# Two transformer layers, then a recurrent linear-attention layer with a 32-expert feed-forward

A Trainium2 kernel in raw Bass, and a series of changes to it. Each change is traced through the code, then its result is given.

The kernel builds four instruction lists, `sp`, `act`, `dve` and `pe`, and emits each one on its own engine. `Queue.wait` adds a semaphore wait unless `seen` already covers it, and `Queue.do` raises the queue's own semaphore by 1; `act` and `dve` have depth 1, so each operation waits for the one before it. Weights arrive through `load_chunk` into slots of `RG`, or also of `BIG` when `wide`, and a slot is loaded again only after the `rel` count raised by its last matmul. PSUM banks are handed out by `take`, and `fr(b)` gives the token of the last reader of a bank. Small parameters sit in `SM1`, which is filled from `sm1` for the first two layers and from `sm2` afterwards.

## The inputs

The reference program's inputs, by name, type and shape:

~~~text
x: float32 [1, 256, 1024]
c: float32 [1, 1024]
ctx: float32 [1, 256, 1024]
c_ctx: float32 [1024]
w_ada: float32 [2, 1024, 6144]
b_ada: float32 [2, 6144]
g_pre_mix: float32 [2, 1024]
w_in: float32 [2, 1024, 1536]
sink: float32 [2, 8]
w_sgu: float32 [2, 4, 128, 128]
b_sgu: float32 [2, 4, 128]
g_sgu: float32 [2, 4, 64]
g_mix: float32 [2, 1024]
w_out: float32 [2, 1024, 1024]
g_post_mix: float32 [2, 1024]
g_pre_ff: float32 [2, 1024]
w_ff1: float32 [2, 1024, 4096]
w_ff2: float32 [2, 4096, 1024]
g_post_ff: float32 [2, 1024]
p_2: float32 [1, 1, 256, 256]
w_in_2: float32 [1, 1024, 7184]
conv_w_2: float32 [1, 4, 1024]
conv_b_2: float32 [1, 1024]
lru_w_r_2: float32 [1, 8, 128, 128]
lru_b_r_2: float32 [1, 1024]
lru_w_i_2: float32 [1, 8, 128, 128]
lru_b_i_2: float32 [1, 1024]
lru_lambda_2: float32 [1, 1024]
gla_w_gate_2: float32 [1, 16, 512]
gla_b_gate_2: float32 [1, 512]
gla_norm_g_2: float32 [1, 256]
w_out_2: float32 [1, 1024, 1024]
ln1_g_2: float32 [1, 1024]
ln1_b_2: float32 [1, 1024]
w_router_2: float32 [1, 1024, 32]
b_router_2: float32 [1, 32]
w_up_2: float32 [1, 32, 1024, 2048]
b_up_2: float32 [1, 32, 2048]
w_down_2: float32 [1, 32, 1024, 1024]
b_down_2: float32 [1, 32, 1024]
ln2_g_2: float32 [1, 1024]
ln2_b_2: float32 [1, 1024]
w_ple_2: float32 [1, 256, 1024]
w_ple_gate_2: float32 [1, 1024, 1024]
b_ple_gate_2: float32 [1, 1024]
~~~

## The kernel

This version passes the check below. Parts that the changes do not touch are left out, as marked.

~~~python
import math
from contextlib import ExitStack
import numpy as np
import concourse.bass as bass
from concourse import mybir
from concourse.alu_op_type import AluOpType as ALU
F32 = mybir.dt.float32
ACT = mybir.ActivationFunctionType
AX = mybir.AxisListType
NEXP = 32
RING = 6
CW = 4096
def smalls(depth=2):
    one = [("cc", 16), ("ident", 128), ("ropec", 256), ("ropes", 256), ("rot", 128),
           ("bd", 256), ("dftc", 512), ("dfts", 512), ("band", 512)]
    for l in range(depth):
        one += [(f"b_ada{l}", 48), (f"g_pre_mix{l}", 8), (f"g_mix{l}", 8), (f"g_post_mix{l}", 8),
                (f"g_pre_ff{l}", 8), (f"g_post_ff{l}", 8), (f"sink{l}", 16), (f"b_sgu{l}", 256),
                (f"g_sgu{l}", 256), (f"w_sgu{l}", 512)]
    two = [("lev", 1024), ("conv_w", 32), ("conv_b", 8), ("lru_b_r", 8), ("lru_b_i", 8), ("lam", 8),
           ("gla_b", 4), ("gla_g", 2), ("ln1_g", 8), ("ln1_b", 8), ("ln2_g", 8), ("ln2_b", 8),
           ("b_ple", 8), ("b_router", 32), ("b_up", 512), ("w_router", 256), ("w_glr", 128),
           ("w_gate", 512), ("lru_w_r", 1024), ("lru_w_i", 1024), ("p", 512), ("w_ple", 2048)]
    out = []
    for fields in (one, two):
# ... lines 26 to 31 left out
class Queue:
    def __init__(self, name, sem, depth=None):
        self.name = name
        self.sem, self.n, self.items, self.seen, self.depth = sem, 0, [], {}, depth
    def wait(self, *toks):
        for t in toks:
            if t is None:
                continue
            if isinstance(t, list):
                self.wait(*t)
                continue
            s, v = t
            if self.seen.get(s.name, 0) < v:
                self.seen[s.name] = v
                self.items.append(lambda e, s=s, v=v: e.wait_ge(s, v))
    def do(self, fn, *toks):
        self.wait(*toks)
        if self.depth and self.n >= self.depth:
            self.wait((self.sem, self.n + 1 - self.depth))
        self.n += 1
        sem = self.sem
        self.items.append(lambda e: fn(e).then_inc(sem, 1))
        return (self.sem, self.n)
    def quiet(self, fn, *toks):
        self.wait(*toks)
        self.items.append(fn)
    def run(self, e):
        self.regs = [e.alloc_register(f"{self.name}_f{i}") for i in range(NEXP)]
        self.over = e.alloc_register(f"{self.name}_over")
        self.emit(e, self.items)
# ... lines 62 to 72 left out
    def __init__(self, sem):
        self.sem, self.n = sem, 0
def build(nc, A, out):
    (T1, W1), (T2, W2) = smalls()
    ctx = ExitStack()
    with ctx:
        def sb(name, w, p=128):
            return ctx.enter_context(nc.sbuf_tensor(name, [p, w], F32))
        def sem(name):
            return ctx.enter_context(nc.semaphore(name))
        SM1 = sb("SM1", max(W1, W2 + 0))
        XS_ = sb("XS", 4096)
        HN_ = sb("HN", 4096)
        CAT_ = sb("CAT", 4096)
        BIG = sb("BIG", 16384)
        RG = sb("RG", 3 * CW)
        STAT = sb("STAT", 512 * 3)
        MISC = sb("MISC", 1100)
        HOLD = sb("HOLD", 1024)
        SILK = SM1[:, W1:W1 + 256]
        MODT = sb("MODT", 96 * 2 + 16 * 6)
        BD = sb("BDN", 1024, 32)
        PS = ctx.enter_context(nc.psum_tensor("PS", [128, 4096], F32))
        banks = [PS[:, 512 * i:512 * i + 512] for i in range(8)]
        pe, act, dve = Queue("pe", sem("s_pe")), Queue("act", sem("s_act"), 1), Queue("dve", sem("s_dve"), 1)
        sp = Queue("sp", sem("s_sp"))
        rel = Counter(sem("s_rel"))
        s_slot = [sem(f"s_slot{i}") for i in range(RING)]
        s_sm = sem("s_sm")
        s_sm2 = sem("s_sm2")
        s_in = sem("s_in")
        s_sm3 = sem("s_sm3")
        FLAG = ctx.enter_context(nc.sbuf_tensor("FLAG", [1, 40], mybir.dt.int32))
        s_out = sem("s_out")
        def view(t, off, *dims):
            w = int(np.prod(dims))
            a = t[:, off:off + w]
            if len(dims) == 2:
                a = a.rearrange("p (a b) -> p a b", a=dims[0])
            elif len(dims) == 3:
                a = a.rearrange("p (a b c) -> p a b c", a=dims[0], b=dims[1])
            return a
        def s1(n, *dims):
            o, w = T1[n]
            return view(SM1, o, *(dims or (w,)))
        def s2(n, *dims):
            o, w = T2[n]
            return view(SM1, o, *(dims or (w,)))
        def mm(bank_ap, pairs, *waits, start=True, stop=True, last=None, check=True):
            n = len(pairs)
            tok = None
            pe.wait(*waits)
            for i, (l, r) in enumerate(pairs):
                st, sp_ = start and i == 0, stop and i == n - 1
                def f(e, l=l, r=r, st=st, sp_=sp_):
                    return e.matmul(bank_ap, l, r, start=st, stop=sp_, skip_group_check=not check)
                if i < n - 1:
                    pe.quiet(f)
                elif last is not None:
                    last.n += 1
                    pe.quiet(lambda e, f=f: f(e).then_inc(last.sem, 1))
                    tok = (last.sem, last.n)
                else:
                    tok = pe.do(f)
            return tok
# ... lines 138 to 141 left out
        def take():
            while True:
                b = pool[turn[0] % len(pool)]
                turn[0] += 1
                if b not in opened or free[b] is not wait_of[b]:
                    opened.add(b)
                    wait_of[b] = free[b] = ("open", free[b])
                    return b
        def takes(n):
            while True:
                b = pool[turn[0] % len(pool)]
                if b % n == 0 and all(x not in opened or free[x] is not wait_of[x] for x in range(b, b + n)):
                    return [take() for _ in range(n)]
                turn[0] += 1
        wait_of = [None] * 8
        def fr(b):
            return free[b][1] if isinstance(free[b], tuple) and free[b][0] == "open" else free[b]
# ... lines 159 to 161 left out
        def ring(s):
            if s < 3:
                return RG[:, s * CW:(s + 1) * CW]
            return BIG[:, (s - 3) * CW:(s - 2) * CW]
        def load_chunk(src, wide=False, extra=(), at=None):
            s = min((x for x in range(RING if wide else 3) if x not in held), key=lambda x: slot_rel[x][0])
            n, tok = slot_rel[s]
            if n == 1 << 30:
                sp.wait(*extra)
            sp.wait(tok)
            slot_cnt[s] += 16
            sp.quiet(lambda e: e.dma_start(ring(s), src).then_inc(s_slot[s], 16))
            if at is None:
                held.add(s)
            else:
                slot_rel[s] = (at, (rel.sem, at))
            return s, (s_slot[s], slot_cnt[s])
        class Last:
            def __init__(self, tk):
                self.s = [x.name for x in s_slot].index(tk[0].name)
                self.sem = rel.sem
            @property
            def n(self):
                return rel.n
            @n.setter
            def n(self, v):
                rel.n = v
                held.discard(self.s)
                slot_rel[self.s] = (v, (rel.sem, v))
        sp.quiet(lambda e: e.dma_start(SM1[:, 0:W1], A["sm1"]).then_inc(s_sm, 16))
        sp.quiet(lambda e: e.dma_start(XS_[:, :], A["xs"]).then_inc(s_in, 16))
        t_sm, t_in = (s_sm, 16), (s_in, 16)
        XS = XS_[:, :].rearrange("p (k t) -> p k t", k=8)
        HN = HN_[:, :].rearrange("p (k t) -> p k t", k=8)
        CAT = CAT_[:, :].rearrange("p (k t) -> p k t", k=8)
        ones = MISC[:, 0:128]
        epsb = MISC[:, 128:129]
        o512, o256 = MISC[:, 130:258], MISC[:, 258:386]
        onet = MISC[:, 386:642]
        MX, DN, ES, NM, RD = (MISC[:, 642 + 4 * i:646 + 4 * i] for i in range(5))
        SV = MISC[:, 662:1100]
        t_c = []
        t_c.append(dve.do(lambda e: e.memset(ones, 1.0 / 1024)))
        t_c.append(dve.do(lambda e: e.memset(o512, 1.0 / 512)))
        t_c.append(dve.do(lambda e: e.memset(o256, 1.0 / 256)))
        t_c.append(dve.do(lambda e: e.memset(onet, 1.0)))
        t_const = t_c[-1]
        SILP = HOLD[:, 0:256].rearrange("p (k s) -> p k s", s=32)
        ROW = view(SM1, W1 + 256, 2, 512)
        t = dve.do(lambda e: e.memset(HOLD[:, 0:256], 0.0))
        t_sil = act.do(lambda e: e.activation(SILP[:, :, 0:2], s1("cc", 8, 2), ACT.Silu), t_sm, t)
        t_sil = act.do(lambda e: e.activation(SILK, HOLD[:, 0:256], ACT.Copy), t_sil)
        row_free = [None, None]
        n_ada = [0]
        def mod(l):
            return MODT[:, 96 * l:96 * l + 96].rearrange("p (j s) -> p j s", s=2)
        def ada(l, c):
            s, tk = load_chunk(A[f"w_ada{l}"][c])
            w = ring(s).rearrange("p (k n) -> p k n", k=8)
            b = take()
            pe.wait(t_sil, tk, fr(b))
            for k in range(8):
                g = k % 4
                f = (lambda e, k=k, g=g, b=b, w=w: e.matmul(banks[b][32 * g:32 * g + 32, :],
                                                            SILK[:, 32 * k:32 * k + 32],
                                                            w[:, k, :], start=k < 4, stop=k >= 4))
                if k < 7:
                    pe.quiet(f)
                else:
                    Last(tk).n += 1
                    pe.quiet(lambda e, f=f: f(e).then_inc(rel.sem, 1))
            q = n_ada[0] % 2
            n_ada[0] += 1
            t = act.do(lambda e: e.activation(ROW[:, q, :], banks[b][:, :], ACT.Copy), (rel.sem, rel.n), row_free[q])
            free[b] = t
            b2 = take()
            pe.wait(t, fr(b2))
            for j in range(4):
                f = lambda e, j=j: e.transpose(banks[b2][:, 128 * j:128 * j + 128], ROW[:, q, 128 * j:128 * j + 128], s1("ident"))
                tok = pe.do(f) if j == 3 else pe.quiet(f)
            row_free[q] = tok
            dst = mod(l)[:, 4 * c:4 * c + 4, :]
            bias = s1(f"b_ada{l}")[:, 4 * c:4 * c + 4].rearrange("p (j o) -> p j o", o=1).broadcast_to([128, 4, 2])
            part = banks[b2][:, :].rearrange("p (j g s) -> p j g s", j=4, g=4)
            sums = MODT[:, 192:200].rearrange("p (j s) -> p j s", s=2)
            t = dve.do(lambda e: e.tensor_reduce(sums, part[:, :, :, 0:2].rearrange("p j g s -> p j s g"), AX.X, ALU.add), tok)
            free[b2] = t
            return dve.do(lambda e: e.tensor_tensor(dst, sums, bias, ALU.add), t)
        def coef(l, i):
            o = W1 + 1280 + 64 * l + 16 * i
            return SM1[:, o:o + 16].rearrange("p (k s) -> p k s", s=2)
        def gain(l, i, part, g, plus, tok):
            gv = s1(f"{g}{l}").rearrange("p (k o) -> p k o", o=1).broadcast_to([128, 8, 2])
            m = mod(l)[:, 8 * part:8 * part + 8, :]
            return dve.do(lambda e: e.scalar_tensor_tensor(coef(l, i), m, plus, gv, ALU.add, ALU.mult), tok)
        def rstd(bank, T, slot, tok, eps, s=0):
            r = STAT[:, 768 * s + 256 * slot:768 * s + 256 * slot + T]
            me = HOLD[:, 256 * s:256 * s + T]
# ... lines 260 to 282 left out
        def finish(g):
            while True:
                try:
                    next(g)
                except StopIteration as e:
                    return e.value
        def own(t, s):
            return t[:, :, 256 * s:256 * s + 256]
        def prenorm(l, s, toks, ca, part_sh, tok_c, hn_free, eps=1e-6):
            X, N = own(XS, s), own(HN, s)
# ... lines 293 to 302 left out
        def post(l, s, Y, toks, cg, tok_c):
            X = own(XS, s)
            b, tk = yield from meansq(Y, own(HN, s), range(8), 256, ones, toks)
            r, tr = yield from rstd(b, 256, 0, tk, 1e-6, s)
            outt = []
# ... lines 308 to 312 left out
        FFH = view(BIG, 0, 32, 256)
        Q = view(BIG, 8192, 4, 256)
        KZ = view(BIG, 9216, 2, 512)
        V = view(BIG, 10240, 4, 128)
        PT = view(BIG, 10752, 2, 2, 512)
        YM = view(BIG, 10752, 8, 256)
        U = view(BIG, 12800, 2, 256)
        GV = view(BIG, 13312, 2, 256)
        FT = view(BIG, 13824, 2, 256)
        GF = view(BIG, 14336, 2, 2, 256)
        P = view(BIG, 12800, 2, 2, 512)
        TMPA = view(BIG, 15360, 256)
        KR = view(BIG, 15616, 256)
        TMPB = view(BIG, 15872, 512)
        def linear(w, cols, src, T, toks, tk, emit, last_rel):
            for n, c in enumerate(cols):
                b = take()
                tok = mm(banks[b][:, 0:T], [(w[:, k, c:c + 128], src[:, k, 0:T]) for k in range(8)],
                         tk, toks, fr(b), last=Last(tk) if last_rel and n == len(cols) - 1 else None)
                free[b] = emit(n, banks[b][:, 0:T], tok)
        def linears(*a):
            w, cols, src, T, toks, tk, emit, last_rel = a
            for n, c in enumerate(cols):
                linear(w, [c], src, T, toks, tk, lambda _, ps, tok, n=n: emit(n, ps, tok), last_rel and n == len(cols) - 1)
                yield 3.5
        def copy_to(dst, ps, tok, *w):
            return act.do(lambda e: e.activation(dst, ps, ACT.Copy), tok, *w)
        def wchunk(name, c, k=8):
            s, tk = load_chunk(A[name][c])
            return ring(s).rearrange("p (k n) -> p k n", k=k), tk
        ada_t = {}
        mixed = {"ym": None, "p": [None, None], "pt": [None, None], "q": None, "k": None}
        kv = {}
# ... lines 346 to 348 left out
        def keys_values(l, s, w, tk, hn, rel_last):
            N = own(HN, s)
            ks = slice(256 * s, 256 * s + 256)
            def e_k(n, ps, tok):
                if s == 0:
                    return copy_to(KR, ps, tok, mixed["k"])
                copy_to(KZ[0:64, 0, ks], ps[0:64, :], tok, mixed["kv"], t_kz)
                return copy_to(KZ[64:128, 1, ks], ps[64:128, :], tok)
# ... lines 357 to 380 left out
        def mix(l, s):
            N, C = own(HN, s), own(CAT, s)
# ... lines 383 to 388 left out
            def e_q(n, ps, tok):
                t = copy_to(Q[:, n, :], ps, tok, mixed["q"])
                tq.append(t)
                return t
# ... lines 393 to 396 left out
            def e_u(n, ps, tok):
                t = act.do(lambda e: e.activation(U[:, n, :], ps, ACT.Gelu_apprx_tanh), tok, mixed["p"])
                tu.append(t)
                return t
# ... lines 401 to 413 left out
            def e_f(n, ps, tok):
                t = copy_to(FT[:, n, :], ps, tok, mixed["p"])
                tf.append(t)
                return t
# ... lines 418 to 495 left out
            def small(i):
                par = i % 2
                return [x_[:, 2 * par:2 * par + 2] for x_ in (MX, DN, ES, NM, RD)]
# ... lines 499 to 527 left out
            def turned(i, pn):
                par = i % 2
                cp = []
                for hf in range(2):
# ... lines 532 to 537 left out
                    if hf:
                        t = act.do(lambda e, b=b: e.activation(PT[:, par, 1, 0:wd], banks[b][:, 0:wd], ACT.Copy), tok, ptr[par], mixed["pt"])
                    else:
                        t = dve.do(lambda e, b=b: e.tensor_copy(PT[:, par, 0, 0:wd], banks[b][:, 0:wd]), tok, ptr[par], mixed["pt"])
# ... lines 542 to 545 left out
            def values(i, j, qb, cp):
# ... lines 547 to 549 left out
                for kt in range(nk):
                    for hf in range(2):
                        vt = kt if s == 0 else 2 + kt
                        f = lambda e, kt=kt, hf=hf, vt=vt: e.matmul(
                            banks[b][64 * hf:64 * hf + 64, 0:128], V[:, vt, 64 * hf:64 * hf + 64],
                            PT[:, par, hf, kt * 128:kt * 128 + 128], start=kt == 0, stop=kt == nk - 1)
                        tok = pe.do(f) if kt == nk - 1 and hf else pe.quiet(f)
                ptr[par] = tok
                t = act.do(lambda e: e.activation(C[:, j, qb * 128:qb * 128 + 128], banks[b][:, 0:128], ACT.Copy), tok)
                free[b] = t
                ct[j] = t
# ... lines 561 to 575 left out
            yield 2
            gm = s1(f"g_mix{l}")
            mt = []
            for i, (ks, w1_) in enumerate((((6, 7), o256), ((4, 5), o256), ((0, 1, 2, 3), o512))):
# ... lines 580 to 588 left out
                def e_y(n, ps, tok, c=c):
                    t = copy_to(YM[:, 4 * c + n, :], ps, tok)
                    y_t.append(t)
                    return t
                yield from linears(w, [0, 128, 256, 384], C, 256, mt, tk, e_y, True)
            mixed["cat"] = (rel.sem, rel.n)
            while (l, 11) not in ada_t:
                yield 1
            for i, part, g_, plus in ((1, 2, "g_post_mix", 0.0), (2, 4, "g_pre_ff", 1.0), (3, 5, "g_post_ff", 0.0)):
                if (l, i) not in gains:
                    gains[l, i] = gain(l, i, part, g_, plus, ada_t[l, 11])
            xt[s], _ = yield from post(l, s, YM, y_t, 1, gains[l, 3])
            mixed["pt"] = xt[s][-1]
# ... lines 602 to 604 left out
        def ff(l, s):
            N, C = own(HN, s), own(CAT, s)
            hn = yield from prenorm(l, s, xt[s], 2, 3, gains[l, 3], None)
            yield 10
            h_t = []
            for c in range(8):
                w, tk = wchunk(f"w_ff1_{l}", c)
                def e_h(n, ps, tok, c=c):
                    k = 4 * c + n
                    a = act.do(lambda e: e.activation(FFH[:, k, :], ps, ACT.Relu), tok, ffh_free[0])
                    h_t.append(dve.do(lambda e: e.tensor_tensor(FFH[:, k, :], FFH[:, k, :], FFH[:, k, :], ALU.mult), a))
                    return a
                yield from linears(w, [0, 128, 256, 384], N, 256, hn, tk, e_h, True)
            y_t = []
            for c in range(8):
                w, tk = wchunk(f"w_ff2_{l}", c, 32)
                b = take()
                tok = mm(banks[b][:, 0:256], [(w[:, k, :], FFH[:, k, :]) for k in range(32)], tk, fr(b), h_t, last=Last(tk))
                t = copy_to(C[:, c, :], banks[b][:, 0:256], tok, (rel.sem, rel.n))
                free[b] = t
                y_t.append(t)
                yield 13.8
            ffh_free[0] = (rel.sem, rel.n)
            xt[s], _ = yield from post(l, s, C, y_t, 3, gains[l, 3])
            yield 10
        def kv1():
            if (1, 0) not in gains:
                gains[1, 0] = gain(1, 0, 1, "g_pre_mix", 1.0, ada_t[1, 3])
            hn = yield from prenorm(1, 1, xt[1], 0, 0, gains[1, 0], None)
            yield 10
            w, tk = wchunk("w_in1", 1)
            yield from keys_values(1, 1, w, tk, hn, True)
        def adas(l, cs, dt=6):
            for c in cs:
                ada_t[l, c] = ada(l, c)
                yield dt
        def chain(*gs):
            for g in gs:
                yield from g
        def together(*gs):
            clocks = [[0.0, i, g] for i, g in enumerate(gs)]
            while clocks:
                clocks.sort(key=lambda c: c[:2])
                try:
                    clocks[0][0] += next(clocks[0][2])
                except StopIteration:
                    clocks.pop(0)
        def after(g, wait):
            yield wait
            yield from g
        together(adas(0, range(4), 0))
        together(mix(0, 1), adas(0, range(4, 12), 8))
        together(ff(0, 1), mix(0, 0), adas(1, range(0, 12), 17))
        together(ff(0, 0), kv1())
        together(mix(1, 0))
        together(ff(1, 0))
        x_toks = xt[0]
        t_big_free = [(rel.sem, rel.n), (pe.sem, pe.n), x_toks]
        sp.wait(*x_toks)
        sp.wait((pe.sem, pe.n), (act.sem, act.n), (dve.sem, dve.n))
        sp.quiet(lambda e: e.dma_start(SM1[:, 0:W2], A["sm2"]).then_inc(s_sm2, 16))
        sp.quiet(lambda e: e.dma_start(BD[:, :], A["b_down"]).then_inc(s_sm2, 16))
        ID2 = MODT[:, 0:128]
        sp.quiet(lambda e: e.dma_start(ID2, A["ident"]).then_inc(s_sm2, 16))
        t_s2 = (s_sm2, 48)
        T = 256
        XAP = view(BIG, 0, 8, 260)
        XA = view(BIG, 2080, 8, 256)
        R = view(BIG, 4128, 8, 256)
        S_ = view(BIG, 6176, 8, 256)
        I_ = view(BIG, 8224, 8, 256)
        Q2 = view(BIG, 10272, 4, 256)
        K2 = view(BIG, 11296, 4, 256)
        V2 = view(BIG, 12320, 2, 1024)
        LG = view(BIG, 14368, 4, 256)
        GLR = view(BIG, 15392, 256)
        ET = HN_[:, 0:2048].rearrange("p (l t) -> p l t", l=8)
        KE = HN_[:, 2048:4096].rearrange("p (l t) -> p l t", l=8)
        QE = CAT_[:, 0:2048].rearrange("p (l t) -> p l t", l=8)
        YB = CAT_[:, 2048:4096].rearrange("p (k t) -> p k t", k=8)
        ACC = view(BIG, 0, 8, 256)
        H = XS[:, :, 0:256]
        SIDE = XS[:, :, 256:512]
        hsrc = x_toks
        def lin2(name, c, emit, T=256, src=XS, toks=None):
            s, tk = load_chunk(A[name][c])
            w = ring(s).rearrange("p (k n) -> p k n", k=8)
            linear(w, [0, 128, 256, 384], src, T, hsrc if toks is None else toks, tk, emit, True)
        tz = dve.do(lambda e: e.memset(XAP[:, :, 0:3], 0.0), t_big_free)
        txa = [None] * 8
        cw, cb = s2("conv_w", 8, 4), s2("conv_b")
        for c in range(2):
            def e_xa(n, ps, tok, c=c):
                k = 4 * c + n
                t = act.do(lambda e: e.activation(XAP[:, k, 3:259], ps, ACT.Copy), tok, t_big_free)
                a = dve.do(lambda e: e.tensor_scalar(XA[:, k, :], XAP[:, k, 0:256], cw[:, k, 0:1], cb[:, k:k + 1],
                                                    ALU.mult, ALU.add), t, tz, t_s2)
# ... lines 702 to 709 left out
        YA = S_
        def lin2g(name, c, emit):
            s, tk = load_chunk(A[name][c])
            w = ring(s).rearrange("p (k n) -> p k n", k=8)
            yield from linears(w, [0, 128, 256, 384], XS, 256, hsrc, tk, emit, True)
        def qkv():
            def e_q2(n, ps, tok):
                tq2[n] = act.do(lambda e: e.activation(Q2[:, n, :], ps, ACT.Copy, scale=128.0 ** -0.5), tok)
                return tq2[n]
            yield from lin2g("w_in_2", 4, e_q2)
            def e_k2(n, ps, tok):
                tk2[n] = act.do(lambda e: e.activation(K2[:, n, :], ps, ACT.Copy), tok)
                return tk2[n]
            yield from lin2g("w_in_2", 5, e_k2)
# ... lines 724 to 734 left out
        def lru():
            wr_, wi_ = s2("lru_w_r", 8, 128), s2("lru_w_i", 8, 128)
            br_, bi_ = s2("lru_b_r"), s2("lru_b_i")
            tr_, ti_ = [], []
            for k in range(8):
# ... lines 740 to 749 left out
                yield 1
            lam = s2("lam")
            c0, c1, c2, c3, c4 = (SV[:, 64 + 8 * i:72 + 8 * i] for i in range(5))
            t = act.do(lambda e: e.activation(c0, lam, ACT.Abs), t_s2)
# ... lines 754 to 784 left out
        def log_gates():
# ... lines 786 to 789 left out
            free[b] = t
            wg = s2("w_gate", 4, 128)
            gb_ = s2("gla_b")
            yield 2
            G4 = ET.rearrange("p l t -> p (l t)")[:, 0:1024].rearrange("p (h t) -> p h t", h=4)
# ... lines 795 to 810 left out
        GA = SIDE
        def gate(c0_, fn, put):
            for c in range(2):
                def em(n, ps, tok, c=c):
                    return put(4 * c + n, ps, tok)
                yield from lin2g("w_in_2", c0_ + c, em)
        def put_ga(k, ps, tok):
            a = act.do(lambda e: e.activation(GA[:, k, :], ps, ACT.Gelu_apprx_tanh), tok)
            tya[k] = dve.do(lambda e: e.tensor_tensor(YA[:, k, :], YA[:, k, :], GA[:, k, :], ALU.mult), a, ya_t[k])
            return a
        def put_ma(k, ps, tok):
            a = act.do(lambda e: e.activation(XAP[:, k, 0:256], ps, ACT.Sigmoid), tok, ya_t[k])
            tya[k] = dve.do(lambda e: e.tensor_tensor(YA[:, k, :], YA[:, k, :], XAP[:, k, 0:256], ALU.mult), a, tya[k])
            return a
        GB = GA
        def put_go(k, ps, tok):
            tgo[k] = act.do(lambda e: e.activation(GB[:, k, :], ps, ACT.Silu), tok, tya[k])
            return tgo[k]
        def put_mb(k, ps, tok):
            a = act.do(lambda e: e.activation(XAP[:, k, 0:256], ps, ACT.Sigmoid), tok, tya[k])
            tgo[k] = dve.do(lambda e: e.tensor_tensor(GB[:, k, :], GB[:, k, :], XAP[:, k, 0:256], ALU.mult), a, tgo[k])
            return a
        def gla():
            lev = s2("lev", 8, 128)
            gg = s2("gla_g")
            STT = XA.rearrange("p k t -> p (k t)")
            SMK = R.rearrange("p k t -> p (k t)")
            ST = STT[:, 0:384]
            SQO = STT[:, 512:1024].rearrange("p (a t) -> p a t", a=2)
            OC = STT[:, 1024:1536].rearrange("p (a t) -> p a t", a=2)
# ... lines 841 to 843 left out
            for h in range(4):
# ... lines 845 to 892 left out
                ov = banks[b][:, :].rearrange("p (a t) -> p a t", a=2)
                tc = act.do(lambda e, ov=ov: e.activation(OC, ov, ACT.Copy), tok, yb_t[2 * h - 1] if h else None)
                free[b] = tc
                bq, tk_ = yield from meansq(OC, SQO, range(2), 256, o256, [tc, tc])
                r, tr = yield from rstd(bq, 256, 0, tk_, 1e-5)
                for vt in range(2):
                    k = 2 * h + vt
                    t = dve.do(lambda e, vt=vt, k=k, r=r: e.scalar_tensor_tensor(YB[:, k, :], OC[:, vt, :], gg[:, vt:vt + 1], r, ALU.mult, ALU.mult), tr)
                    yb_t[k] = t
        together(chain(log_gates(), qkv()), lru())
        together(chain(gate(2, None, put_ga), gate(10, None, put_ma), gate(8, None, put_go), gate(12, None, put_mb)), gla())
        for k in range(8):
            yb_t[k] = dve.do(lambda e, k=k: e.tensor_tensor(YB[:, k, :], YB[:, k, :], GB[:, k, :], ALU.mult), yb_t[k], tgo[k])
        ym_t = []
        for k in range(8):
            ym_t.append(dve.do(lambda e, k=k: e.tensor_tensor(YB[:, k, :], YB[:, k, :], YA[:, k, :], ALU.add), yb_t[k], tya[k]))
        AL = 2.0 ** 0.25
        H1 = HN[:, :, 0:256]
        H1f = HN
        def layernorm(Z, zt, dst, g_, b_, sq, extra):
            b = take()
            for k in range(8):
                tok = mm(banks[b][:, 0:256], [(ones, Z[:, k, 0:256])], zt[k], fr(b), start=k == 0, stop=k == 7)
            t = dve.do(lambda e, b=b: e.tensor_copy(HOLD[:, 0:256], banks[b][:, 0:256]), tok)
            free[b] = t
            zc = []
            for k in range(8):
                zc.append(dve.do(lambda e, k=k: e.tensor_tensor(Z[:, k, 0:256], Z[:, k, 0:256], HOLD[:, 0:256], ALU.subtract), t))
            b, tk_ = yield from meansq(Z, sq, range(8), 256, ones, zc, extra)
            r, tr = yield from rstd(b, 256, 0, tk_, 1e-5)
            o = []
            for k in range(8):
                a = dve.do(lambda e, k=k: e.scalar_tensor_tensor(Z[:, k, 0:256], Z[:, k, 0:256], s2(g_)[:, k:k + 1], r, ALU.mult, ALU.mult), tr)
                o.append(act.do(lambda e, k=k: e.activation(dst[:, k, 0:256], Z[:, k, 0:256], ACT.Identity, bias=s2(b_)[:, k:k + 1]), a, extra))
            return o
        ztk = []
        for c in range(2):
            def e_z(n, ps, tok, c=c):
                k = 4 * c + n
                t = dve.do(lambda e: e.scalar_tensor_tensor(XS[:, k, 0:256], XS[:, k, 0:256], AL, ps, ALU.mult, ALU.add), tok)
                ztk.append(t)
                return t
            lin2("w_out_2", c, e_z, src=YB, toks=ym_t)
        h1 = finish(layernorm(XS, ztk, HN, "ln1_g", "ln1_b", SIDE, None))
        b = take()
        wro = s2("w_router", 8, 32)
        for tt in range(2):
            tok = mm(banks[b][:, tt * 32:tt * 32 + 32], [(HN[:, k, tt * 128:tt * 128 + 128], wro[:, k, :]) for k in range(8)], h1, fr(b))
        LGT = SV[:, 0:64].rearrange("p (a e) -> p a e", a=2)
        MSK = SV[:, 128:192].rearrange("p (a e) -> p a e", a=2)
        TM = SV[:, 192:256].rearrange("p (a e) -> p a e", a=2)
        GTE = SV[:, 256:320].rearrange("p (a e) -> p a e", a=2)
        EQ = SV[:, 320:384].rearrange("p (a e) -> p a e", a=2)
        M8 = SV[:, 384:400].rearrange("p (a e) -> p a e", a=2)
        c4b = SV[:, 400:408].rearrange("p (a e) -> p a e", a=2)
        brt = s2("b_router").rearrange("p (o e) -> p o e", o=1).broadcast_to([128, 2, 32])
        psl = banks[b][:, 0:64].rearrange("p (a e) -> p a e", a=2)
        t0 = dve.do(lambda e: e.tensor_tensor(LGT, psl, brt, ALU.add), tok)
        free[b] = t0
        GT = SV
# ... lines 953 to 970 left out
        for tt in range(2):
            pe.wait(gtk[tt], fr(b))
            tok = pe.do(lambda e, tt=tt, b=b: e.transpose(banks[b][0:32, tt * 128:tt * 128 + 128], GTE[:, tt, :], ID2[:, :]))
        GTT = STAT[0:32, 1024:1280]
        t_gt = copy_to(GTT, banks[b][0:32, 0:256], tok)
# ... lines 976 to 980 left out
        ACTT = CAT_[:, 0:2048].rearrange("p (k t) -> p k t", k=8)
        GBC = CAT_[:, 2048:2560].rearrange("p (a t) -> p a t", a=2)
        GH = CAT_[:, 2560:3072].rearrange("p (a t) -> p a t", a=2)
        SG = CAT_[:, 3072:3584].rearrange("p (a t) -> p a t", a=2)
        UH = CAT_[:, 3584:4096].rearrange("p (a t) -> p a t", a=2)
        bup = s2("b_up", 32, 16)
        t = dve.do(lambda e: e.memset(view(BIG, 12288, 2048), 0.0), (act.sem, act.n), (pe.sem, pe.n), (rel.sem, rel.n))
        sp.wait((act.sem, act.n), (dve.sem, dve.n), (pe.sem, pe.n), (rel.sem, rel.n))
        sp.quiet(lambda e: e.dma_start(BIG[0:32, 12288:14336], A["b_up_rows"]).then_inc(s_sm3, 16))
        sp.quiet(lambda e: e.dma_start(HOLD[:, 256:512], A["iota"]).then_inc(s_sm3, 16))
        sp.quiet(lambda e: e.dma_start(HOLD[:, 768:896], A["tri"]).then_inc(s_sm3, 16))
        t_bupr = [t, (s_sm3, 48)]
        IOTA, IOTA2, TRI, ONE1 = HOLD[:, 256:384], HOLD[:, 384:512], HOLD[:, 768:896], onet[:, 0:128]
# ... lines 994 to 996 left out
        def accap(d):
            return banks[acc_b[d // 2]][:, (d % 2) * 256:(d % 2) * 256 + 256]
        for d in range(8):
            mm(accap(d), [(BD[0:32, d * 128:d * 128 + 128], GTT)], t_gt, t_s2, start=d % 2 == 0, stop=False, check=False)
        rel0 = rel.n
        load = []
# ... lines 1003 to 1005 left out
        def dense():
# ... lines 1007 to 1010 left out
            for ex in range(NEXP):
                b = take()
                selw = ID2[0:32, ex:ex + 1].broadcast_to([32, 128])
                tok = mm(banks[b][:, 0:256], [(selw, GTT)], fr(b), t_s2)
                tgb = copy_to(GBC[:, ex % 2, :], banks[b][:, 0:256], tok, gbc_free)
# ... lines 1016 to 1048 left out
        HTM = XS_[:, 0:2048].rearrange("p (a d) -> p a d", a=2)
        XG = [XS_[:, 2048 + 1024 * i:3072 + 1024 * i].rearrange("p (k s) -> p k s", k=8) for i in range(2)]
        AV = CAT_[:, 0:1024]
        AVT = CAT_[:, 1024:2048]
        YV = CAT_[:, 2048:3072]
        SEL = CAT_[:, 3072:3328].rearrange("p (a s) -> p a s", a=2)
        SELG = CAT_[:, 3328:3584].rearrange("p (a s) -> p a s", a=2)
        SCZ = CAT_[:, 3584:4096].rearrange("p (h t) -> p h t", h=2)
        SCF = view(BIG, 15872, 256)
        G1_, S1_, U1_ = (view(BIG, 14336 + 512 * i, 2, 256) for i in range(3))
        BUPR = view(BIG, 12288, 2048)
        LENS = NEXP
# ... lines 1061 to 1066 left out
        def gather(ex, ts, x_free):
            X = XG[ex % 2]
# ... lines 1069 to 1080 left out
        def expert(ex, wide, st):
            xg_t, sel_read, scat_read = st["xg"], st["sel_read"], st["scat"]
            X = XG[ex % 2]
            C = 128 if wide else 64
# ... lines 1085 to 1092 left out
            for c in range(4):
# ... lines 1094 to 1098 left out
                for k in range(9):
                    for h in range(1 if wide else 2):
# ... lines 1101 to 1108 left out
                        if k == 8 and h == (0 if wide else 1):
                            rel.n += 1
                            pe.quiet(lambda e, f=f: f(e).then_inc(rel.sem, 1))
                        else:
                            pe.quiet(f)
                tok = (rel.sem, rel.n)
                H_ = 2 if wide else 1
# ... lines 1116 to 1140 left out
            for half in range(2):
                b = take()
                pe.wait(av[2 * half + 1], fr(b))
                W_ = 512 if wide else 256
# ... lines 1145 to 1154 left out
            T_ = AVT[:, 0:8 * C].rearrange("p (k s) -> p k s", k=8)
            yt = []
            for c in range(2):
# ... lines 1158 to 1161 left out
                for k in range(8):
                    for h in range(1 if wide else 2):
# ... lines 1164 to 1168 left out
                        if k == 7 and h == (0 if wide else 1):
                            rel.n += 1
                            pe.quiet(lambda e, f=f: f(e).then_inc(rel.sem, 1))
                        else:
                            pe.quiet(f)
                W_ = 512 if wide else 256
                t = act.do(lambda e, b=b, c=c: e.activation(YV[:, c * W_:c * W_ + W_], banks[b][:, 0:W_], ACT.Copy),
                           (rel.sem, rel.n), scat_read)
                free[b] = t
# ... lines 1178 to 1188 left out
        def snap():
            return [(q, q.n, dict(q.seen)) for q in queues], rel.n, list(free), turn[0]
        def restore(sn):
            for q, n, seen in sn[0]:
                q.n, q.seen, q.items = n, dict(seen), []
            rel.n, turn[0] = sn[1], sn[3]
            free[:] = sn[2]
# ... lines 1196 to 1213 left out
        POS = SV[:, 0:64].rearrange("p (a e) -> p a e", a=2)
        t = dve.do(lambda e: e.tensor_copy(SV[:, 0:64], banks[bq_][:, 0:64]), tok)
        CNT = SV[0:1, 408:440 - 2]
# ... lines 1217 to 1221 left out
        for tt in range(2):
            for half in range(2):
                b = take()
                pe.wait(h1, fr(b))
                for i in range(4):
                    k = 4 * half + i
                    f = lambda e, b=b, i=i, k=k, tt=tt: e.transpose(banks[b][:, i * 128:i * 128 + 128], HN[:, k, tt * 128:tt * 128 + 128], ID2)
                    tok = pe.do(f) if i == 3 else pe.quiet(f)
                t = act.do(lambda e, b=b, half=half, tt=tt: e.activation(HTM[:, tt, 512 * half:512 * half + 512], banks[b][:, :], ACT.Copy), tok)
                free[b] = t
                tks.append(t)
        t_htm = tks
        for q in queues:
            q.wait(t_flag, (pe.sem, pe.n), (act.sem, act.n), (dve.sem, dve.n))
            def ld(e, q=q):
                e.load(q.regs, FLAG[0:1, 0:32])
                return e.load(q.over, FLAG[0:1, 32:33])
            q.quiet(ld)
        def sparse():
            for h in range(2):
# ... lines 1242 to 1249 left out
                def go(wide):
                    s_ = dict(st0)
                    expert(ex, wide, s_)
                    ends.append(s_)
# ... lines 1254 to 1258 left out
        def path(body, tag):
            for q in queues:
                q.sem, q.n = sems[tag][q], 0
            body()
            for q in queues:
                q.wait((q.sem, q.n))
                q.quiet(lambda e: e.sem_inc(s_join, 1))
        sems = {tag: {q: sem(f"s_{q.name}_{tag}") for q in queues} for tag in ("f", "g")}
        s_join = sem("s_join")
# ... lines 1268 to 1275 left out
            free[i] = None
        t_acc = (rel.sem, rel.n)
        Z2 = XS
        zt = []
        for k in range(8):
            zt.append(dve.do(lambda e, k=k: e.scalar_tensor_tensor(XS[:, k, 0:256], HN[:, k, 0:256], AL, accap(k), ALU.mult, ALU.add), t_acc))
        for i in range(4):
            free[i] = zt[-1]
        pool[:] = list(range(8))
        h2 = finish(layernorm(XS, zt, HN, "ln2_g", "ln2_b", SIDE, zt[-1]))
        ZO = CAT_[:, 0:2048].rearrange("p (k t) -> p k t", k=8)
        OUTB = XS[:, :, 0:256]
        pT = s2("p", 2, 256)
        wp = s2("w_ple", 2, 1024)
        fin = []
        for c in range(2):
            s, tk = load_chunk(A["w_ple_gate"][c], True)
            w = ring(s).rearrange("p (k n) -> p k n", k=8)
            def e_p(n, ps, tok, c=c):
                k = 4 * c + n
                a = act.do(lambda e: e.activation(ZO[:, k, :], ps, ACT.Sigmoid, bias=s2("b_ple")[:, k:k + 1]), tok, t_acc)
                b = take()
                tok2 = mm(banks[b][:, 0:256], [(wp[:, i, k * 128:k * 128 + 128], pT[:, i, :]) for i in range(2)], fr(b))
                t = dve.do(lambda e: e.tensor_tensor(ZO[:, k, :], ZO[:, k, :], banks[b][:, 0:256], ALU.mult), a, tok2)
                free[b] = t
                fin.append(dve.do(lambda e: e.tensor_tensor(ZO[:, k, :], ZO[:, k, :], HN[:, k, 0:256], ALU.add), t))
                return a
            linear(w, [0, 128, 256, 384], HN, 256, h2, tk, e_p, True)
            sp.wait(fin[-1])
            sp.quiet(lambda e, c=c: e.dma_start(out[:, 4 * c:4 * c + 4, :], ZO[:, 4 * c:4 * c + 4, :]).then_inc(s_out, 16))
        sp.wait((s_out, 32))
        block = ctx.enter_context(nc.Block())
        @block.sync
        def _(e):
            sp.emit(e, sp.items)
        @block.scalar
        def _(e):
            act.run(e)
        @block.vector
        def _(e):
            dve.run(e)
        @block.tensor
        def _(e):
            pe.run(e)
def constants():
    c = {}
    c["ident"] = np.eye(128)
    pos = np.arange(256)
    row, col = (pos // 64).astype(np.float32), (pos % 64).astype(np.float32)
# ... lines 1325 to 1327 left out
    c["ropec"] = np.tile(np.cos(ang).T, (2, 1))
    c["ropes"] = np.tile(np.sin(ang).T, (2, 1))
# ... lines 1330 to 1362 left out
def col(v):
    return v.reshape(-1, 128).T
def tiles8(w):
    n = w.shape[1] // 512
    return np.ascontiguousarray(w.reshape(8, 128, n, 512).transpose(2, 1, 0, 3)).reshape(n, 128, 4096)
def layout(inp):
    f = {k: np.asarray(v) for k, v in inp.items()}
    con = constants()
    (T1, W1), (T2, W2) = smalls()
    perm = np.concatenate([np.concatenate([np.arange(64 * j, 64 * j + 64), np.arange(64 * (j + 4), 64 * (j + 4) + 64)]) for j in range(4)])
    rows = np.concatenate([perm, np.arange(512, 1024)])
    v = dict(con)
    v["cc"] = np.stack([col(f["c"][0]), col(f["c_ctx"])], -1)
    A = {}
    for l in range(2):
# ... lines 1378 to 1391 left out
        A[f"w_ff2_{l}"] = np.ascontiguousarray(f["w_ff2"][l].reshape(32, 128, 8, 128).transpose(2, 1, 0, 3)).reshape(8, 128, 4096)
    A["sm1"] = pack(T1, W1, v)
    xs = np.concatenate([f["x"][0], f["ctx"][0]], 0)
    A["xs"] = np.ascontiguousarray(xs.T.reshape(8, 128, 512).transpose(1, 0, 2)).reshape(128, 4096)
    A["ident"] = con["ident"].astype(np.float32)
    w2 = f["w_in_2"][0]
    A["w_in_2"] = tiles8(np.concatenate([w2[:, :5120], w2[:, 5136:]], 1))
# ... lines 1399 to 1411 left out
    u["p"] = f["p_2"][0, 0].T.reshape(2, 128, 256).transpose(1, 0, 2)
    u["w_ple"] = f["w_ple_2"][0].reshape(2, 128, 1024).transpose(1, 0, 2)
    A["sm2"] = pack(T2, W2, u)
    A["b_down"] = f["b_down_2"][0]
    A["b_up_rows"] = f["b_up_2"][0].reshape(32, 2, 4, 2, 128).transpose(0, 2, 3, 1, 4).reshape(32, 2048)
    i = np.arange(128)
# ... lines 1418 to 1426 left out
def kernel(**inputs):
# ... lines 1428 to 1431 left out
    A = {n: nc.dram_tensor(f"in_{n}", a.shape, mybir.dt.from_np(a.dtype), kind="ExternalInput").ap() for n, a in arrays.items()}
    out = nc.dram_tensor("out_t", (128, 8, 256), F32, kind="ExternalOutput").ap()
# ... lines 1434 to 1438 left out
~~~

## The check

Each version is built for the chip and then run in the instruction-level simulator with its race detector on. The run must end, and the outputs must be finite and agree with the reference within bounds. A version can fail by a data race (a PSUM bank conflict among them), a semaphore race, a deadlock, NaN or inf, wrong values, a read of memory that it has not written, or a refusal by the build. The simulator fills memory that was never written with NaN and refuses most reads of bytes that still belong to an earlier tile.

## Change 1, to the kernel above

~~~diff
--- before.py
+++ after.py
@@ -660,12 +660,12 @@
         together(ff(1, 0))
         x_toks = xt[0]
         t_big_free = [(rel.sem, rel.n), (pe.sem, pe.n), x_toks]
-        sp.wait(*x_toks)
-        sp.wait((pe.sem, pe.n), (act.sem, act.n), (dve.sem, dve.n))
-        sp.quiet(lambda e: e.dma_start(SM1[:, 0:W2], A["sm2"]).then_inc(s_sm2, 16))
-        sp.quiet(lambda e: e.dma_start(BD[:, :], A["b_down"]).then_inc(s_sm2, 16))
+        act.wait(*x_toks)
+        act.wait((pe.sem, pe.n), (act.sem, act.n), (dve.sem, dve.n))
+        act.quiet(lambda e: e.dma_start(SM1[:, 0:W2], A["sm2"]).then_inc(s_sm2, 16))
+        act.quiet(lambda e: e.dma_start(BD[:, :], A["b_down"]).then_inc(s_sm2, 16))
         ID2 = MODT[:, 0:128]
-        sp.quiet(lambda e: e.dma_start(ID2, A["ident"]).then_inc(s_sm2, 16))
+        act.quiet(lambda e: e.dma_start(ID2, A["ident"]).then_inc(s_sm2, 16))
         t_s2 = (s_sm2, 48)
         T = 256
         XAP = view(BIG, 0, 8, 260)
~~~

The change moves the loads of `sm2` into `SM1`, `b_down` into `BD` and `ident` into `ID2`, with the waits before them, from the `sp` queue to the `act` queue. Two things are to be checked: whether every earlier access to `SM1`, `BD` and `MODT` has finished before these loads write, and whether later `load_chunk` transfers on `sp` are ordered by their own slot waits.

`x_toks`, `pe.n`, `act.n` and `dve.n` are now awaited on `act`, the queue that issues the three loads. Until then `SM1` and `MODT` are used by compute queues: `act` writes `SILK` and `ROW`, `dve` writes `coef` and `mod(l)`, `pe` reads `SILK` and `ident`. The `sm1` load has ended too, since the Silu on `act` waited for `t_sm`. Depth 1 makes the `act` and `dve` counts cover all earlier operations there. Matmuls end in program order, as the Trainium skill states under "TensorE: Matmul & The Clock Gate", so the last counted one covers those before it. The matmuls on `BD` wait for `t_s2`, and three loads raise `s_sm2` by 3 × 16 = 48. Every awaited count belongs to an item listed earlier, so no circle arises.

`load_chunk` without `wide` picks slots 0 to 2, which lie in `RG`, and `sp.wait(tok)` waits for the `rel` count of the slot's last matmul. The moved waits no longer advance `seen` of `sp`, and `sp.wait((act.sem, act.n), (dve.sem, dve.n), (pe.sem, pe.n), (rel.sem, rel.n))` before `b_up_rows` emits its own waits. Both places hold.

Verdict: it passes the check.

Result: the version passed the check.

## Change 2, on top of change 1

~~~diff
--- before.py
+++ after.py
@@ -102,6 +102,7 @@
         s_sm2 = sem("s_sm2")
         s_in = sem("s_in")
         s_sm3 = sem("s_sm3")
+        s_cc = sem("s_cc")
         FLAG = ctx.enter_context(nc.sbuf_tensor("FLAG", [1, 40], mybir.dt.int32))
         s_out = sem("s_out")
         def view(t, off, *dims):
@@ -188,8 +189,8 @@
                 rel.n = v
                 held.discard(self.s)
                 slot_rel[self.s] = (v, (rel.sem, v))
-        sp.quiet(lambda e: e.dma_start(SM1[:, 0:W1], A["sm1"]).then_inc(s_sm, 16))
-        sp.quiet(lambda e: e.dma_start(XS_[:, :], A["xs"]).then_inc(s_in, 16))
+        sp.quiet(lambda e: e.dma_start(SM1[:, 0:144], A["sm1"][:, 0:144]).then_inc(s_cc, 16))
+        act.quiet(lambda e: e.dma_start(XS_[:, :], A["xs"]).then_inc(s_in, 16))
         t_sm, t_in = (s_sm, 16), (s_in, 16)
         XS = XS_[:, :].rearrange("p (k t) -> p k t", k=8)
         HN = HN_[:, :].rearrange("p (k t) -> p k t", k=8)
@@ -209,7 +210,7 @@
         SILP = HOLD[:, 0:256].rearrange("p (k s) -> p k s", s=32)
         ROW = view(SM1, W1 + 256, 2, 512)
         t = dve.do(lambda e: e.memset(HOLD[:, 0:256], 0.0))
-        t_sil = act.do(lambda e: e.activation(SILP[:, :, 0:2], s1("cc", 8, 2), ACT.Silu), t_sm, t)
+        t_sil = act.do(lambda e: e.activation(SILP[:, :, 0:2], s1("cc", 8, 2), ACT.Silu), (s_cc, 16), t)
         t_sil = act.do(lambda e: e.activation(SILK, HOLD[:, 0:256], ACT.Copy), t_sil)
         row_free = [None, None]
         n_ada = [0]
@@ -244,6 +245,7 @@
             bias = s1(f"b_ada{l}")[:, 4 * c:4 * c + 4].rearrange("p (j o) -> p j o", o=1).broadcast_to([128, 4, 2])
             part = banks[b2][:, :].rearrange("p (j g s) -> p j g s", j=4, g=4)
             sums = MODT[:, 192:200].rearrange("p (j s) -> p j s", s=2)
+            dve.wait(t_sm)
             t = dve.do(lambda e: e.tensor_reduce(sums, part[:, :, :, 0:2].rearrange("p j g s -> p j s g"), AX.X, ALU.add), tok)
             free[b2] = t
             return dve.do(lambda e: e.tensor_tensor(dst, sums, bias, ALU.add), t)
@@ -652,7 +654,13 @@
         def after(g, wait):
             yield wait
             yield from g
-        together(adas(0, range(4), 0))
+        ada_t[0, 0] = ada(0, 0)
+        sp.quiet(lambda e: e.dma_start(SM1[:, 144:W1], A["sm1"][:, 144:W1]).then_inc(s_sm, 16))
+        for q in (pe, act, dve):
+            q.wait((s_cc, 16))
+        together(adas(0, range(1, 4), 0))
+        pe.wait(t_sm)
+        act.wait(t_sm)
         together(mix(0, 1), adas(0, range(4, 12), 8))
         together(ff(0, 1), mix(0, 0), adas(1, range(0, 12), 17))
         together(ff(0, 0), kv1())
@@ -903,6 +911,13 @@
         together(chain(gate(2, None, put_ga), gate(10, None, put_ma), gate(8, None, put_go), gate(12, None, put_mb)), gla())
         for k in range(8):
             yb_t[k] = dve.do(lambda e, k=k: e.tensor_tensor(YB[:, k, :], YB[:, k, :], GB[:, k, :], ALU.mult), yb_t[k], tgo[k])
+        pT = s2("p", 2, 256)
+        wp = s2("w_ple", 2, 1024)
+        PW = own(HN, 1)
+        for k in range(8):
+            b = take()
+            tok = mm(banks[b][:, 0:256], [(wp[:, i, k * 128:k * 128 + 128], pT[:, i, :]) for i in range(2)], fr(b))
+            free[b] = act.do(lambda e, k=k, b=b: e.activation(PW[:, k, :], banks[b][:, 0:256], ACT.Copy), tok, (pe.sem, pe.n), (dve.sem, dve.n))
         ym_t = []
         for k in range(8):
             ym_t.append(dve.do(lambda e, k=k: e.tensor_tensor(YB[:, k, :], YB[:, k, :], YA[:, k, :], ALU.add), yb_t[k], tya[k]))
@@ -1285,8 +1300,6 @@
         h2 = finish(layernorm(XS, zt, HN, "ln2_g", "ln2_b", SIDE, zt[-1]))
         ZO = CAT_[:, 0:2048].rearrange("p (k t) -> p k t", k=8)
         OUTB = XS[:, :, 0:256]
-        pT = s2("p", 2, 256)
-        wp = s2("w_ple", 2, 1024)
         fin = []
         for c in range(2):
             s, tk = load_chunk(A["w_ple_gate"][c], True)
@@ -1294,10 +1307,7 @@
             def e_p(n, ps, tok, c=c):
                 k = 4 * c + n
                 a = act.do(lambda e: e.activation(ZO[:, k, :], ps, ACT.Sigmoid, bias=s2("b_ple")[:, k:k + 1]), tok, t_acc)
-                b = take()
-                tok2 = mm(banks[b][:, 0:256], [(wp[:, i, k * 128:k * 128 + 128], pT[:, i, :]) for i in range(2)], fr(b))
-                t = dve.do(lambda e: e.tensor_tensor(ZO[:, k, :], ZO[:, k, :], banks[b][:, 0:256], ALU.mult), a, tok2)
-                free[b] = t
+                t = dve.do(lambda e: e.tensor_tensor(ZO[:, k, :], ZO[:, k, :], PW[:, k, :], ALU.mult), a)
                 fin.append(dve.do(lambda e: e.tensor_tensor(ZO[:, k, :], ZO[:, k, :], HN[:, k, 0:256], ALU.add), t))
                 return a
             linear(w, [0, 128, 256, 384], HN, 256, h2, tk, e_p, True)
~~~

The change splits the `sm1` load between `s_cc` and `s_sm`, moves the `xs` load to `act`, and computes the `w_ple` products early into `PW`, which `e_p` then reads. Two things are to be checked: whether every read of `SM1[:, 144:W1]` is ordered after `s_sm` reaches 16, and whether `PW` in `HN` is untouched by others from its Copy until its multiply.

`SM1[:, 0:144]` is `cc` (16) plus `ident` (128). The Silu waits for `s_cc`, and `pe` enters `ada(0, 0)` behind `t_sil`, so its transposes with `ident` follow that load. `sp` issues columns 144 to 4831 after the first chunk, for which `rel.n` is 0, so no compute holds it back. `b_ada0` is read on `dve` behind `dve.wait(t_sm)`, which also precedes each later `dve` read such as `gain`. `pe` and `act` wait for the same 16 before `mix(0, 1)`.

`PW` is columns 256 to 511 of each `HN` row, which the earlier `ET` and `KE` overlap. Each Copy waits for `(pe.sem, pe.n)` and `(dve.sem, dve.n)`, and `act` runs one operation at a time, so the work of `gla` has ended. `wp` and `pT` are loaded by then: `act` waited for `t_s2` at `lam`, and the 32 gate groups since, through at most eight banks, made `pe` wait for later `act` tokens. Both `layernorm` calls write `dst[:, k, 0:256]`; the expert buffers are cut from `XS_`, `CAT_` and `BIG`. The memset of `view(BIG, 12288, 2048)` makes `dve` wait for `(act.sem, act.n)`, which covers all eight Copies before the multiply. Both places hold.

Verdict: it passes the check.

Result: the version passed the check.

## Change 3, on top of change 2

~~~diff
--- before.py
+++ after.py
@@ -245,7 +245,6 @@
             bias = s1(f"b_ada{l}")[:, 4 * c:4 * c + 4].rearrange("p (j o) -> p j o", o=1).broadcast_to([128, 4, 2])
             part = banks[b2][:, :].rearrange("p (j g s) -> p j g s", j=4, g=4)
             sums = MODT[:, 192:200].rearrange("p (j s) -> p j s", s=2)
-            dve.wait(t_sm)
             t = dve.do(lambda e: e.tensor_reduce(sums, part[:, :, :, 0:2].rearrange("p j g s -> p j s g"), AX.X, ALU.add), tok)
             free[b2] = t
             return dve.do(lambda e: e.tensor_tensor(dst, sums, bias, ALU.add), t)
~~~

The change removes `dve.wait(t_sm)` from `ada`, leaving the explicit waits on `t_sm` that `pe` and `act` make before the first `mix`. Two things are to be checked: whether the `tensor_tensor` that reads `bias` from `SM1` is ordered after the load that increments `s_sm`, and whether later `dve` reads of `SM1[:, 144:W1]`, as in `gain`, are ordered after it too.

The `tensor_tensor` of `ada(0, 0)` reads `b_ada0`, columns 2576 to 2579 of `SM1`, which belong to the load that raises `s_sm`. It waits for the `tensor_reduce`, which takes `tok` of the transposes; those follow the Copy into `ROW`, and that follows the matmuls, which wait for `t_sil` and `tk`. `t_sil` leads back to `(s_cc, 16)`, columns 0 to 143. `tk` is the chunk that `sp` issues before `SM1[:, 144:W1]`. `pe.wait(t_sm)` and `act.wait(t_sm)` are listed after the four `ada` calls, so they hold back none of these steps.

No chunk issued later on `sp` is in this chain, and the Trainium skill's "DMA: Bandwidth & Descriptors" lets only the full completion count show that data has landed. No link carries `s_sm`, so `dve` reads `bias` while the load may still be writing it.

The printed `gain` calls on `ada_t[l, 11]` come later: the transposes of `ada(0, 11)` stand behind `pe.wait(t_sm)`, which orders those reads. It does not reach back to the first four `ada` calls, where the race lies.

Verdict: it fails with a data race.

Result: the version failed with a data race.

~~~text
RaceCondition: Single-core race (core 0)
READ(SM1) without proper synchronization with prior op WRITE(SM1) that updates s_sm to 16, but this READ only waited on s_sm >= 0. The prior op is SDMA packets on HWDGE queue of SP (qSPDynamicHW) engines 0,1,2,3,4,5,6,7,8,9,10,11,12,13,14,15 (#2 on engine 0).
Prior Instruction I-54 :  SP DMACopy out=[dt.float32@SM1_set+144:[[7182, 128], [1, 4688]]] in=[dt.float32@in_sm1_set+144:[[4832, 128], [1, 4688]]] queue=qSPDynamicHW mode=Copy oob_is_err=True cce_op=AluOpType.bypass single_packet=False ant_dge_precooked=True  update:S[s_sm]+=16
Current Instruction I-5306 : DVE TensorTensor wait:S[s_dve]>=8 out=[dt.float32@MODT_set:[[288, 128], [1, 8]]] in=[dt.float32@MODT_set+192:[[288, 128], [1, 8]], dt.float32@SM1_set+2576:[[7182, 128], [1, 4], [0, 2]]] op=AluOpType.add  update:S[s_dve]++1
~~~

## Change 4, to the kernel above

~~~diff
--- before.py
+++ after.py
@@ -903,6 +903,13 @@
         together(chain(gate(2, None, put_ga), gate(10, None, put_ma), gate(8, None, put_go), gate(12, None, put_mb)), gla())
         for k in range(8):
             yb_t[k] = dve.do(lambda e, k=k: e.tensor_tensor(YB[:, k, :], YB[:, k, :], GB[:, k, :], ALU.mult), yb_t[k], tgo[k])
+        pT = s2("p", 2, 256)
+        wp = s2("w_ple", 2, 1024)
+        PW = own(HN, 1)
+        for k in range(8):
+            b = take()
+            tok = mm(banks[b][:, 0:256], [(wp[:, i, k * 128:k * 128 + 128], pT[:, i, :]) for i in range(2)], fr(b))
+            free[b] = act.do(lambda e, k=k, b=b: e.activation(PW[:, k, :], banks[b][:, 0:256], ACT.Copy), tok, (pe.sem, pe.n), (dve.sem, dve.n))
         ym_t = []
         for k in range(8):
             ym_t.append(dve.do(lambda e, k=k: e.tensor_tensor(YB[:, k, :], YB[:, k, :], YA[:, k, :], ALU.add), yb_t[k], tya[k]))
@@ -1285,8 +1292,6 @@
         h2 = finish(layernorm(XS, zt, HN, "ln2_g", "ln2_b", SIDE, zt[-1]))
         ZO = CAT_[:, 0:2048].rearrange("p (k t) -> p k t", k=8)
         OUTB = XS[:, :, 0:256]
-        pT = s2("p", 2, 256)
-        wp = s2("w_ple", 2, 1024)
         fin = []
         for c in range(2):
             s, tk = load_chunk(A["w_ple_gate"][c], True)
@@ -1294,10 +1299,7 @@
             def e_p(n, ps, tok, c=c):
                 k = 4 * c + n
                 a = act.do(lambda e: e.activation(ZO[:, k, :], ps, ACT.Sigmoid, bias=s2("b_ple")[:, k:k + 1]), tok, t_acc)
-                b = take()
-                tok2 = mm(banks[b][:, 0:256], [(wp[:, i, k * 128:k * 128 + 128], pT[:, i, :]) for i in range(2)], fr(b))
-                t = dve.do(lambda e: e.tensor_tensor(ZO[:, k, :], ZO[:, k, :], banks[b][:, 0:256], ALU.mult), a, tok2)
-                free[b] = t
+                t = dve.do(lambda e: e.tensor_tensor(ZO[:, k, :], ZO[:, k, :], PW[:, k, :], ALU.mult), a)
                 fin.append(dve.do(lambda e: e.tensor_tensor(ZO[:, k, :], ZO[:, k, :], HN[:, k, 0:256], ALU.add), t))
                 return a
             linear(w, [0, 128, 256, 384], HN, 256, h2, tk, e_p, True)
~~~

The change computes the `w_ple` products before the `YB` and `YA` sums, stores them in `PW`, the second half of `HN`, and has `e_p` multiply by `PW` instead of a PSUM bank. Two things are to be checked: whether `own(HN, 1)` holds no live data and stays untouched until `e_p`, and whether the multiply, waiting only on `a`, is ordered after the Copy into `PW`.

`own(HN, 1)` is columns 256 to 511 of each of the eight `HN` rows. `ET` and `KE` lie across them and serve the gate and `gla` work, whose two `together` calls are listed before. Each Copy waits for `(pe.sem, pe.n)` and `(dve.sem, dve.n)`, and `act` has depth 1, so those users have ended. The operands `wp` and `pT` are loaded: `act` waited for `t_s2` at `lam`, and `pe` then ran 32 gate groups through at most eight banks, waiting for later `act` tokens. Afterwards `layernorm` writes `dst[:, k, 0:256]`, and the transposes and `linear` read columns 0 to 255. The expert views `HTM`, `XG`, `AV`, `YV`, `ACTT` and `BUPR` lie in `XS_`, `CAT_` and `BIG`.

The multiply names only `a`, but `dve` has already passed the memset of `view(BIG, 12288, 2048)`, which waits for `(act.sem, act.n)`. That count was taken after the eight Copies were listed, so it covers all of them, and `PW` is complete when `e_p` reads it.

Verdict: it passes the check.

Result: the version passed the check.

## Change 5, on top of change 2

~~~diff
--- before.py
+++ after.py
@@ -189,8 +189,8 @@
                 rel.n = v
                 held.discard(self.s)
                 slot_rel[self.s] = (v, (rel.sem, v))
-        sp.quiet(lambda e: e.dma_start(SM1[:, 0:144], A["sm1"][:, 0:144]).then_inc(s_cc, 16))
-        act.quiet(lambda e: e.dma_start(XS_[:, :], A["xs"]).then_inc(s_in, 16))
+        sp.quiet(lambda e: e.dma_start(SM1[:, 0:W1], A["sm1"]).then_inc(s_sm, 16))
+        sp.quiet(lambda e: e.dma_start(XS_[:, :], A["xs"]).then_inc(s_in, 16))
         t_sm, t_in = (s_sm, 16), (s_in, 16)
         XS = XS_[:, :].rearrange("p (k t) -> p k t", k=8)
         HN = HN_[:, :].rearrange("p (k t) -> p k t", k=8)
~~~

The change restores the full `sm1` load on `s_sm` and the `xs` load on `sp`, keeping the `s_cc` waits and the later load of `SM1[:, 144:W1]`. Two things are to be checked: whether `s_cc` reaches the 16 that the Silu and the queues wait for, and whether the second load, also incrementing `s_sm`, is ordered against the first load and readers released by `t_sm`.

`s_cc` took its 16 from the load of `SM1[:, 0:144]`. The diff removes that line, while `(s_cc, 16)` stays on the Silu and in the loop over `pe`, `act` and `dve`. `act` therefore parks at the Silu with 0 of 16. Such a stall is established only once every queue has come to rest.

`sp` is still moving. It issues the full load of columns 0 to 4831, then `xs`, then the first chunk with `rel.n` at 0, then `SM1[:, 144:W1]`. The last writes 4688 columns that the first also writes, and no wait for `s_sm` stands between them. The Trainium skill's "DMA: Bandwidth & Descriptors" says that descriptors of one queue start in order, yet an earlier one may not have finished writing. The two writes of `SM1` are unordered, and this race is met before the stall.

Both loads carry the same bytes of `A["sm1"]`, so the overlap alone would leave right values on a chip. `s_sm` now heads for 32, however, so 16 proves neither load complete, and the missing `s_cc` would hang the chip.

Verdict: it fails with a data race.

Result: the version failed with a data race.

~~~text
RaceCondition: Single-core race (core 0)
WRITE(SM1) without proper synchronization with prior op WRITE(SM1) that updates s_sm to 16, but this WRITE only waited on s_sm >= 0. Both are SDMA packets (numbered per (queue, engine) ring, over the whole run, in the order their producers registered them): prior is packets on HWDGE queue of SP (qSPDynamicHW) engines 0,1,2,3,4,5,6,7,8,9,10,11,12,13,14,15 (#0 on engine 0); current is packets on HWDGE queue of SP (qSPDynamicHW) engines 0,1,2,3,4,5,6,7,8,9,10,11,12,13,14,15 (#3 on engine 0): same ring (engine 0), but no packet from #0 up to (not including) #3 carries DMB or WB, and a bit on the l [cut]
[cut]
~~~
